# A change to a kernel

A Trainium2 kernel in raw Bass. Each change is traced through the code before it is run; then its result is given, and at the end why.

## The inputs

From the reference program:

~~~python
D_MODEL = 1024
BATCH = 1
SEQ = 128
DEPTH = 2
DEC_BATCH = 1
DEC_SEQ = 256
PAST_LEN = 128
GRID_W = 64
N_EVEN = (DEPTH + 1) // 2
N_ODD = DEPTH // 2
RMS_EPS = 1e-6
NEG_INF = -1e30
SSD_INNER = D_MODEL
SSD_HEADDIM = 64
SSD_HEADS = SSD_INNER // SSD_HEADDIM
SSD_GROUPS = 2
SSD_STATE = 128
SSD_CONV = 5
SSD_CHUNK = 128
SSD_XBC = SSD_INNER + 2 * SSD_GROUPS * SSD_STATE
HY_CH = D_MODEL
HY_ORDER = 2
HY_SHORT = 3
HY_BANDS = 16
HY_FEAT = 1 + 2 * HY_BANDS
HY_HID = 64
HY_MIN_DECAY = abs(math.log(1e-2) / 1.5)
HY_MAX_DECAY = abs(math.log(1e-2) / 0.3)
EVEN_IN = SSD_INNER + SSD_XBC + SSD_HEADS + 3 * HY_CH
EVEN_OUT = SSD_INNER + HY_CH
HEAD_DIM = 64
NA_HEADS = D_MODEL // 128
NA_WIDTH = NA_HEADS * HEAD_DIM
NA_WIN_R = 8
NA_WIN_C = 16
NA_QCB = 16
NA_KCB = NA_QCB + NA_WIN_C
MLA_HEADS = D_MODEL // 128
MLA_Q_RANK = D_MODEL // 4
MLA_KV_RANK = D_MODEL // 8
MLA_NOPE = 64
MLA_ROPE = 32
MLA_V = 64
MLA_QK = MLA_NOPE + MLA_ROPE
ROPE_FREQS = MLA_ROPE // 4
MOE_GROUPS = 4
~~~

The reference program's inputs, by name, type and shape:

~~~text
x_prompt: float32 [1, 128, 1024]
x_sample: float32 [1, 256, 1024]
state_ssd: float32 [1, 1, 2, 16, 64, 128]
cache_na_k: float32 [1, 1, 8, 128, 64]
cache_na_v: float32 [1, 1, 8, 128, 64]
cache_mla_ckv: float32 [1, 1, 128, 128]
cache_mla_krope: float32 [1, 1, 128, 32]
c: float32 [1, 1024]
c_ctx: float32 [1024]
w_ada: float32 [2, 1024, 6144]
b_ada: float32 [2, 6144]
norm_mix: float32 [2, 1024]
norm_ffn: float32 [2, 1024]
norm_final: float32 [1024]
ev_w_in: float32 [1, 1024, 5648]
ev_conv_w: float32 [1, 5, 1536]
ev_conv_b: float32 [1, 1536]
ssd_A_log: float32 [1, 2, 16]
ssd_dt_bias: float32 [1, 2, 16]
ssd_d: float32 [1, 16]
ssd_norm: float32 [1, 1024]
hy_conv_w: float32 [1, 3, 3072]
hy_conv_b: float32 [1, 3072]
hy_w1: float32 [1, 33, 64]
hy_b1: float32 [1, 64]
hy_w2: float32 [1, 64, 64]
hy_b2: float32 [1, 64]
hy_w3: float32 [1, 64, 4096]
hy_freq: float32 [1, 2, 64]
hy_bias: float32 [1, 2, 1024]
ev_w_out: float32 [1, 2048, 1024]
od_w_in: float32 [1, 1024, 1952]
mla_q_norm: float32 [1, 256]
mla_w_uq: float32 [1, 256, 768]
mla_kv_norm: float32 [1, 128]
mla_w_ukv: float32 [1, 128, 1024]
na_rel_bias: float32 [1, 8, 15, 31]
od_w_out: float32 [1, 1024, 1024]
moe_w_gr: float32 [2, 1024, 4]
moe_b_gr: float32 [2, 4]
moe_w_er: float32 [2, 1024, 32]
moe_b_er: float32 [2, 32]
moe_w_gate: float32 [2, 32, 1024, 256]
moe_w_up: float32 [2, 32, 1024, 256]
moe_w_down: float32 [2, 32, 256, 1024]
~~~

## The kernel

This version passes the check below. Parts that the changes do not touch are left out, as marked.

~~~python
from contextlib import ExitStack
import math
import numpy as np
import concourse.bass as bass
from concourse import mybir
F32 = mybir.dt.float32
I32 = mybir.dt.int32
BF16 = mybir.dt.bfloat16
ALU = mybir.AluOpType
ACT = mybir.ActivationFunctionType
AX_X = mybir.AxisListType.X
P = 128
D = 1024
KD = D // P
LP, LS = 128, 256
T = LP + LS
# ... lines 17 to 19 left out
HEADS, HDIM, STATE, GROUPS = 16, 64, 128, 2
# ... lines 21 to 24 left out
HY_TAPS, HY_HID, HY_FEAT, HY_BANDS = 3, 64, 33, 16
COL_XBC, COL_DT, COL_HY = D, D + XBC, D + XBC + HEADS
AH, AD = 8, 64
GRID_W, WIN_R, WIN_C = 64, 8, 16
ROPE = 32
QK = AD + ROPE
QR = 256
E, PERG, NG, HID = 32, 8, 4, 256
CAP = 64
# ... lines 34 to 41 left out
ROUNDS = T // CAP
BIG = 1e30
SLOT, NSLOT = 4096, 6
# ... lines 45 to 51 left out
    for kind in [("xbc",)] * 3 + [("z",)] * 2 + [("hy", q) for q in range(3) for _ in range(2)]:
# ... lines 53 to 74 left out
TURNS = [(kind, i, g) for kind in ("na", "ml") for g in range(AH // 2) for i in ("p", 0, 1)]
# ... lines 76 to 85 left out
def bank_plan():
# ... lines 87 to 98 left out
    def scaled(which, t, early="", own=(None, None)):
# ... lines 100 to 172 left out
        for t, bank in ((0, 6), (2, 7)):
# ... lines 174 to 231 left out
    def spread(l):
        job(("pick", l), "act", None, 7)
# ... lines 234 to 248 left out
    for c in range(8):
        job(("qk", c), "act", ("od", c // 4) if c % 4 == 3 else None)
# ... lines 251 to 266 left out
    for n in range(2):
        for a in range(2):
            job(("score", n, a), "act", None, 2 * n + a)
    for t in range(NT):
        job(("v", t), "act", ("od", 2) if t == 2 else None, (6, 7, 4)[t])
    for n in range(len(TURNS) + 1):
        if n + 2 < len(TURNS):
            for a in range(2):
                job(("score", n + 2, a), "act", None, (n + 2) % 2 * 2 + a)
        if n >= len(TURNS) - 1:
            job(("odout", 0, n - len(TURNS) + 1), "dve", None, n - len(TURNS) + 1)
        if n >= 1:
            job(("mixed", n - 1), "act", None, 6 + (n - 1) % 2)
# ... lines 280 to 298 left out
    at, held, banks, prior = 7, {}, [], []
    for i, (_, _, _, bank) in enumerate(PLAN):
# ... lines 301 to 310 left out
LAST_SCORES_NA = ("score", len(TURNS) // 2 - 1, 1)
LAST_MIXED = ("mixed", len(TURNS) - 1)
# ... lines 313 to 323 left out
assert max(NROWS) <= P
C_ID, C_LT, C_ONE, C_GT, C_LE, C_GE = (i * P for i in range(6))
NCST = 6 * P
def host_constants():
# ... lines 328 to 334 stand in the diff
        f = a[:, None] * (a[None, :] + 0.5) * th
        parts = [np.cos(f), -np.sin(f), np.cos(f).T / n, -np.sin(f).T / n]
        return np.stack([x.reshape(n // P, P, n).transpose(1, 0, 2).reshape(P, -1) for x in parts], 1)
    def halves(n):
        h = n // 2
        i = np.arange(h)
        even, odd = 2 * i, n - 1 - 2 * i
        a = np.arange(n, dtype=np.float64)[:, None]
        f = a * (even + 0.5) * math.pi / n
        filt = [np.cos(f)[0::2], np.cos(f)[1::2], -np.sin(f)[0::2], -np.sin(f)[1::2]]
        both = [(np.cos(x) + np.sin(x), np.cos(x) - np.sin(x))
# ... lines 346 to 348 left out
        return np.concatenate(filt + to + back, 1)
    dft_all = np.concatenate([dft(LP).reshape(P, -1), halves(LS)], 1).astype(np.float32)
    by_parity = np.concatenate([np.arange(0, LS, 2), np.arange(1, LS, 2)])
    def times(n):
        return np.linspace(0.0, 1.0, n)
    def feat(n):
        t = times(n)[:, None]
        w = 2.0 * math.pi * np.arange(n) / n
        bands = np.linspace(1e-4, HY_BANDS - 1, HY_BANDS)
        ang = w[:, None] * bands[None]
        return np.concatenate([t, np.cos(ang), -np.sin(ang)], -1).T
    feats = np.concatenate([feat(LP), feat(LS)[:, by_parity]], 1).astype(np.float32)
    deltas = np.linspace(abs(math.log(1e-2) / 1.5), abs(math.log(1e-2) / 0.3), D)
    t = np.concatenate([times(LP), times(LS)[by_parity]])
    decay = np.exp(-t[:, None] * deltas).astype(np.float32).reshape(NT, P, D)
    q = np.arange(LS) % GRID_W
    c0 = np.clip(q - WIN_C // 2, 0, GRID_W - WIN_C)
    ok = (q[None, :] >= c0[:, None]) & (q[None, :] < c0[:, None] + WIN_C)
    mask = np.where(ok, 0.0, -BIG).astype(np.float32).reshape(2, P, LS)[:, ::-1]
    nf = ROPE // 4
    inv = 10000.0 ** (-np.arange(nf) / nf)
    pos = np.stack([np.arange(LS) // GRID_W, np.arange(LS) % GRID_W])
    ang = pos[:, None, :] * inv[None, :, None]
    rope = np.stack([np.stack([np.cos(ang), np.cos(ang)], 1), np.stack([-np.sin(ang), np.sin(ang)], 1)])
    rope = np.tile(rope.reshape(2, ROPE, LS).transpose(1, 0, 2), (P // ROPE, 1, 1)).astype(np.float32)
    place = np.arange(CAP)
    spread = place % 8 * 8 + (place // 8 + place % 8) % 8
    slots = np.empty(T)
    for r in range(ROUNDS):
        slots[r * CAP + spread] = r * CAP + place
    slots = np.tile(slots, (P, 1)).astype(np.float32)
    entry = np.stack(np.broadcast_arrays((np.arange(NT) * P - 4096)[None, None, :], i[:, None, None] + 1, (np.arange(2) * T)[None, :, None]), -1)
    small = np.concatenate([np.tile(np.arange(ROUNDS) * CAP, (P, 1)), entry.reshape(P, -1), np.tile(8 - np.arange(8), (P, 1)),
                            np.where(i < HY_HID, 1, -1)[:, None]], 1).astype(np.float32)
# ... lines 383 to 389 stand in the diff
        sems = {}
        def S(name):
            if name not in sems:
                sems[name] = ctx.enter_context(nc.semaphore(name))
            return sems[name]
        def sb(name, shape, dt=F32):
            return ctx.enter_context(nc.sbuf_tensor(name, shape, dt))
        ring = sb("ring", [P, NSLOT * SLOT])
        xR = sb("xR", [P, NT, D])
# ... lines 399 to 406 left out
        small = sb("small", [P, ROUNDS + 6 * NT + PERG + 2 + NT])
        sgn, eps = small[:, -5:-4], small[:, -4:-3]
        counti = sb("counti", [P, 1], I32)
        ar = sb("arena", [P, 19744])
        psum = ctx.enter_context(nc.psum_tensor("bank", [P, 8, 512], F32))
        banks = [psum[:, i, :] for i in range(8)]
        gates_d = nc.dram_tensor("gates", (2, 2, 2, D), F32).ap()
        rows_d = [nc.dram_tensor("rows%d" % l, (T, D), F32).ap() for l in range(2)]
        outs_d = [nc.dram_tensor("expert_rows%d" % l, (2 * T, D), F32).ap() for l in range(2)]
        ident = cst[:, C_ID:C_ID + P]
        after, upto = cst[:, C_GT:C_GT + P], cst[:, C_LE:C_LE + P]
        before, since = cst[:, C_LT:C_LT + P], cst[:, C_GE:C_GE + P]
        ones = cst[:, C_ONE:C_ONE + P]
        def area(at, *shape):
            n = int(np.prod(shape))
            assert at + n <= 19744, (at, shape)
            v = ar[:, at:at + n]
            if len(shape) == 2:
                v = v.rearrange("p (a b) -> p a b", a=shape[0])
            if len(shape) == 3:
                v = v.rearrange("p (a b c) -> p a b c", a=shape[0], b=shape[1])
            return v
# ... lines 429 to 432 left out
        pick = scr[:, 512:536]
        ada_rows = rstdw[:, :]
        xn = {w: area(at, NT, D) for w, at in (("mix0", 8192), ("ffn0", 0), ("mix1", 14336), ("ffn1", 0))}
        unread = rstdw[:, 2 * P:4 * P].bitcast(BF16)
        nsum = scr[:, 618:624].rearrange("p (t h) -> p t h", t=NT)
        nrs = small[:, -3:]
        spare = scr[:, 511:512]
        gstage = area(14336, 2, 512)
        grows = (area(18432, D), area(2 * D, D))
# ... lines 442 to 444 left out
        xtok = area(7680, NT, D)
# ... lines 446 to 457 left out
        sent = area(15616, 4, D)
# ... lines 459 to 503 left out
        qT = area(0, 4, T)
        kT = area(1536, 4, 4 * P)
# ... lines 506 to 510 left out
        rope = area(8192, 2, LS)
# ... lines 512 to 517 left out
        vm = area(16384, 4, 512)
        ckto = area(18432, P)
        krto = area(18560, ROPE)
        ckctok = area(18592, P)
# ... lines 522 to 528 stand in the diff
        wqr = mla[:, 1024:1536].rearrange("p (k n) -> p k n", k=2)
        wk, wv = mla[:, 1536:2048], mla[:, 2048:2560]
        sqq = mla[:, 2560:3328].rearrange("p (k n) -> p k n", k=2)
        sqkv, rkv = mla[:, 3328:3712], mla[:, 3712:4096]
        nbias = ring[:, 4 * SLOT:5 * SLOT].rearrange("p (i h n) -> p i h n", i=2, h=AH)
# ... lines 534 to 536 left out
        qrot = heads_at[:, 0:2 * LS].rearrange("p (r n) -> p r n", r=2)
        oT = hT
# ... lines 539 to 541 left out
        ob, xsT, hidT = area(0, D), area(D, D), area(18528, HID)
        htok = area(3072, NT, D)
        onehots = [area(at, NT, T // 2).bitcast(BF16) for at in (18880, D)]
        rmask = area(18816, NT * E // 2).bitcast(BF16)
        rtok = area(18528, 3 * NT * E).bitcast(BF16).rearrange("p (c t e x) -> p c t e x", c=2, t=NT, x=3)
        rsc = area(0, D)
        ahead = [area(6144 + SLOT * i, SLOT) for i in range(3)]
        yg = [area(6144 + 2048 * t, 2, D) for t in range(NT)]
        gff_row, gfin_row = area(12288, 2, D)[0:1, :, :], area(2048, D)[0:1, :]
# ... lines 551 to 555 left out
        thr, entry = small[:, 0:ROUNDS], small[:, ROUNDS:ROUNDS + 6 * NT].rearrange("p (a x) -> p a x", x=3)
        tie = small[:, ROUNDS + 6 * NT:ROUNDS + 6 * NT + PERG]
# ... lines 558 to 575 left out
        def backwards(ap):
            step, n = ap.ap[-1]
            return bass.AP(ap.tensor, ap.offset + step * (n - 1), [*ap.ap[:-1], [-step, n]])
        done = S("pe_done")
        taken = {x: S(x + "_took") for x in ("act", "dve", "rows", "turn")}
        def full(eng, *name):
            eng.wait_ge(done, JOB[name] + 1)
        def took(eng, *name):
            i = JOB[name]
            if TAKER[i] == "none" and name[0] == "U":
                i += 1
            if TAKER[i] == "weighed":
                eng.wait_ge(S("weighed"), 2 * NT * name[1] + 4 * name[2] + name[3] + 1)
            elif TAKER[i] == "summed":
                eng.wait_ge(S("weighed"), 2 * NT * name[1] + 2 * name[2] + name[3] + 1)
            elif TAKER[i] in ("act_chunks", "dve_chunks"):
                chunk_taken(eng, TAKER[i][:3], int(name[1][-1]), 3)
            elif TAKER[i] == "first":
                first_taken(eng, name[3], 3)
            elif TAKER[i] != "none":
                eng.wait_ge(taken[TAKER[i]], RANK[i])
# ... lines 597 to 601 left out
        def bank(*name):
            return banks[BANK[JOB[name]]]
# ... lines 604 to 612 left out
        def block_source(b):
# ... lines 614 to 619 left out
            if b[0] == "hy":
                c0 = COL_HY + b[1] * D + b[2] * 512
# ... lines 622 to 648 left out
        def _(sp):
            for t in range(NT):
                src = A["x_prompt"][0] if t == 0 else A["x_sample"][0, (t - 1) * P:t * P, :]
                sp.dma_start(xR[:, t, :], src).then_inc(S("x_in"), 16)
            def static_load(k, first_after_experts):
                s = k % NSLOT
                if k == len(FIRST) - 1:
                    sp.wait_ge(done, JOB[LAST_SPEC_S] + 1)
                elif k == SSD_NEXT:
                    sp.wait_ge(done, JOB[("y", NT - 1, 3)] + 1)
                elif k >= NSLOT and not first_after_experts:
                    sp.wait_ge(done, LAST_USE[LOADS[k - NSLOT]] + 1)
                sp.dma_start(block_view(LOADS[k]), block_source(LOADS[k])).then_inc(S("full%d" % s), 16)
# ... lines 662 to 665 left out
            def halves(dst):
                return dst.rearrange("p (e m) -> p e m", e=2)
            def ahead_load(l, part):
                if l == 0:
                    sp.wait_ge(done, JOB[LAST_UTK if part == 0 else LAST_INV] + 1)
                else:
                    sp.wait_ge(done, JOB[LAST_MIXED] + 1)
                    sp.wait_ge(S("cache_out"), 64)
                sp.dma_start(halves(ahead[part]), expert_source(l, AHEAD, part)).then_inc(expert_sem(l, 2, part), 16)
            def first_load(l, m, part):
                s = 3 * m + part
                last = max(k for k in range(len(FIRST) if l == 0 else len(LOADS)) if k % NSLOT == s)
                if l == 0 and s == HY_SLOTS[0]:
# ... lines 679 to 684 stand in the diff
                    sp.wait_ge(S("wout_used"), LOADS[last][1] + 1)
                else:
                    sp.wait_ge(done, LAST_USE[LOADS[last]] + 1)
                sp.dma_start(halves(expert_place(m, part)), expert_source(l, m, part)).then_inc(expert_sem(l, m, part), 16)
            def late_load(l):
                sp.wait_ge(S("gather%d_0" % l), 16)
                sp.dma_start(halves(late), expert_source(l, 3, 0)).then_inc(expert_sem(l, 3, 0), 16)
            def next_load(l, used, n, b, pair, part):
                place = place_of(n, part, b)
                sp.wait_ge(S(("g_done%d", "gu_done%d", "down_done%d")[part] % l), used + 1)
                sp.dma_start(halves(expert_place(place, part)), expert_source(l, pair, part)).then_inc(expert_sem(l, place, part), 16)
            def expert_loads(l):
# ... lines 697 to 721 left out
                r = trips(sp, l)
                with sp.Fori(4, r - 2) as i:
# ... lines 724 to 732 left out
                sp.wait_ge(S("down_done%d" % l), len(PLACES[2]))
                sp.dma_start(halves(expert_place(2, 2)), expert_source(l, PAIRS - 2, 2)).then_inc(expert_sem(l, 2, 2), 16)
# ... lines 735 to 737 left out
            def row_loads(l, r):
                even, odd = sp.to_reg(16 * r), sp.to_reg(16 * r - 16)
                sp.wait_ge(S("stored%d_0" % l), even)
                sp.wait_ge(S("stored%d_1" % l), odd)
                src = outs_d[l].rearrange("(c t p) n -> t p c n", c=2, p=P)
                for h in range(2):
                    sp.dma_start(yg[0][:, :, wide(h)], src[0][:, :, wide(h)]).then_inc(S("yg0%d" % h), 16)
                for t in range(1, NT):
                    sp.dma_start(yg[t], src[t]).then_inc(S("yg%d" % t), 16)
            n1 = len(FIRST)
            first_k = LOAD_AT[("xbc", 0)]
            for k in range(n1 - 1):
                if k == first_k:
                    sp.dma_start(block_view(LOADS[k])[:, 0:4, :], block_source(LOADS[k])[:, 0:4, :]).then_inc(S("first_x_in"), 16)
                else:
                    static_load(k, False)
                if k + 1 == SSD_NEXT:
                    for l in range(2):
                        for c in range(2):
                            sp.dma_start(outs_d[l][c * T:(c + 1) * T, :], K["k_zero"]).then_inc(S("blank"), 16)
                if k == LOAD_AT[("ada", 0, 3)]:
                    sp.dma_start(block_view(("xbc", 0))[:, 4:8, :], block_source(("xbc", 0))[:, 4:8, :])\
# ... lines 760 to 762 left out
            for k in range(n1, len(LOADS)):
                s = k % NSLOT
                gone = 2 * r - (1 if s < 3 else 0)
                sp.wait_ge(S("down_done0") if s % 3 == 2 else S("gu_done0"), gone)
# ... lines 767 to 770 left out
        def _(pe):
# ... lines 772 to 779 left out
            def mm(out, lhsT, rhs, start, stop_):
                return nc.tensor.matmul(out, lhsT, rhs, start=start, stop=stop_, skip_group_check=True)
# ... lines 782 to 1010 left out
            def outputs(step, t, q):
# ... lines 1012 to 1015 left out
                for pair in range(2):
                    for term in range(2 if t else 1):
                        for side in range(2):
                            j = 2 * pair + side
                            o = ps[side * HDIM:(side + 1) * HDIM, pair * P:(pair + 1) * P]
                            hp = slice((4 * q + j) * HDIM, (4 * q + j + 1) * HDIM)
# ... lines 1022 to 1233 left out
            def moe(l):
# ... lines 1235 to 1344 left out
                ps = open_bank("pick", l)
# ... lines 1346 to 1360 left out
                took(pe, "pick", l)
# ... lines 1362 to 1404 left out
            for c in range(8):
                if c % 4 == 0:
                    arrived(("od", c // 4))
                project(("qk", c), block_view(("od", c // 4)), c % 4 * P, hT)
# ... lines 1409 to 1415 stand in the diff
                    ps = open_bank("ss", "kv")
                    pe.wait_ge(S("sq"), sq_base("kv") + 1)
                    mm(ps[:, 0:T], ones, sqkv, True, True).then_inc(done, 1)
            ps = open_bank("mctx")
# ... lines 1420 to 1444 left out
            ps = open_bank("ktok")
            took(pe, "qk", 7)
            for c in range(4):
# ... lines 1448 to 1454 stand in the diff
            def scores(n):
                kind, i, g = TURNS[n]
                q0 = 0 if i == "p" else LP + i * P
                ps = [open_bank("score", n, a) for a in range(2)]
                if kind == "na":
                    if n == 0:
                        took(pe, "kctx")
                    nk = P if i == "p" else LS + P
# ... lines 1463 to 1476 stand in the diff
                keys, nk = (slice(0, P), P) if i == "p" else (slice(P, 4 * P), 3 * P)
                for a in range(2):
                    hp = slice(a * AD, (a + 1) * AD)
                    mm(ps[a][:, 0:nk], qnT[hp, g, q0:q0 + P], knT[hp, g, keys], True, False)
                for a in range(2):
                    r, j = divmod(2 * g + a, P // ROPE)
                    rp = slice(j * ROPE, (j + 1) * ROPE)
                    nc.tensor.matmul(ps[a][:, 0:nk], qrT[rp, r, q0:q0 + P], krT[rp, keys], start=False, stop=True,
                                     tile_position=(j * ROPE, 0), skip_group_check=True).then_inc(done, 1)
            def turned(n):
                nk = 1 if TURNS[n][1] == "p" else 3
                pe.wait_ge(S("prob"), n + 1)
                for a in range(2):
                    ps = open_bank("turned", n, a)
                    for j in range(nk):
                        last = tr(ps[:, j * P:(j + 1) * P], prob[n % 3][:, a, j * P:(j + 1) * P])
                    last.then_inc(done, 1)
            def mixed(n):
                kind, i, g = TURNS[n]
                nk = 1 if i == "p" else 3
                ps = open_bank("mixed", n)
                for a in range(2):
                    took(pe, "turned", n, a)
                for j in range(nk):
                    for a in range(2):
                        hv = slice((2 * g + a) * AD, (2 * g + a + 1) * AD)
                        if kind == "na":
# ... lines 1504 to 1506 left out
                        last = mm(ps[a * AD:(a + 1) * AD, 0:P], v, probT[n % 2][:, a, j * P:(j + 1) * P], j == 0, j == nk - 1)
# ... lines 1508 to 1517 left out
            for n in range(len(TURNS) + 1):
# ... lines 1519 to 1524 left out
                if n >= 1:
                    mixed(n - 1)
# ... lines 1527 to 1532 left out
        def _(act):
            A_ = nc.scalar.activation
            def take_cst():
                act.dma_start(cst[:, :], K["k_cst"]).then_inc(S("cst_in"), 16)
            for i, tile in enumerate(ROWS):
                at = 0
                for name, n in tile:
# ... lines 1540 to 1542 left out
                    elif len(src.shape) == 2:
# ... lines 1544 to 1550 left out
            def root(which, width):
                full(act, "ss", which)
                A_(rstd, bank("ss", which)[:, 0:T], ACT.Sqrt, bias=eps[:, 0:1], scale=1.0 / width).then_inc(taken["act"], 1)
            squared = [0]
            def squares(t, h):
                A_(unread, xR[:, t, wide(h)], ACT.Square, scale=D ** -0.5, accum_out=nsum[:, t, h:h + 1]).then_inc(S("xsq"), 1)
# ... lines 1557 to 1564 left out
            def scale(which, t):
                act.wait_ge(S("xrs"), NT * NORMS.index(which) + t + 1)
                A_(xn[which][:, t, 0:512], xR[:, t, 0:512], ACT.Copy, scale=nrs[:, t:t + 1]).then_inc(S("xn0"), 1)
# ... lines 1568 to 1580 left out
            def ada(l, b0):
                if (l, b0 + 1) in ADA_ENDS:
# ... lines 1583 to 1585 left out
                    A_(ada_rows, bank("adaw", l, b0 + 1)[:, :], ACT.Copy).then_inc(taken["act"], 1)
# ... lines 1587 to 1621 left out
            for c in range(KX + 1):
                if c < KX:
# ... lines 1624 to 1628 left out
                    A_(cpad[:, c % 2, 2 * PAD + LP:2 * PAD + T], ps[:, LP:T], ACT.Copy).then_inc(taken["act"], 1)
                    ada_after("xbc", c)
                if c:
                    act.wait_ge(S("conv"), c)
                    A_(xbcT[:, c - 1, 0:LP], cacc[:, (c - 1) % 2, 0:LP], ACT.Silu)
                    A_(xbcT[:, c - 1, LP:T], cacc[:, (c - 1) % 2, LP + PAD:T + PAD], ACT.Silu).then_inc(S("xbc"), 1)
# ... lines 1635 to 1695 left out
            def pad_chunk(c):
# ... lines 1697 to 1699 left out
                A_(hpad[:, c % 2, 2 + LP:2 + T], ps[:, LP:T], ACT.Copy).then_inc(taken["act"], 1)
# ... lines 1701 to 1710 left out
            for c in range(3 * KD):
# ... lines 1712 to 1714 left out
                if ("hy", c // KD, c % KD) in F_AFTER:
                    i = F_AFTER[("hy", c // KD, c % KD)]
                    act.wait_ge(S("farg"), i + 1)
                    dst = h1[0:HY_HID, :] if i == 0 else hsP
                    src = farg[0:HY_HID, :] if i == 0 else farg
                    A_(dst, src, ACT.Sin).then_inc(S("fsin"), 1)
# ... lines 1721 to 1753 left out
            def moe(l):
                which, name = "ffn%d" % l, ("wout", "odout")[l]
                for t in range(NT):
# ... lines 1757 to 1763 left out
                    scale(which, t)
# ... lines 1765 to 1810 left out
                for t in range(1, NT):
                    A_(diag0[:, t, :], ident, ACT.Copy, scale=ysw[:, t:t + 1])
                full(act, "pick", l)
                A_(pick_slot, bank("pick", l)[:, 0:T].rearrange("p (t n) -> p t n", t=NT), ACT.Copy).then_inc(taken["act"], 1)
# ... lines 1815 to 1817 left out
                for h in range(2):
                    act.wait_ge(S("yg0%d" % h), 16 * (l + 1))
                    A_(yg[0][:, 0, wide(h)], yg[0][:, 0, wide(h)], ACT.Copy, scale=ysw[:, 0:1]).then_inc(S("first_choice"), 1)
# ... lines 1821 to 1828 left out
                if l == 0:
                    scale("mix1", 0)
                measure(1)
                if l == 0:
                    take_scaled("mix1", 0)
                    scale("mix1", 1)
                    measure(2)
                    scale("mix1", 2)
# ... lines 1837 to 1845 left out
            A_(krsum, bank("kr")[:, 0:T], ACT.Copy).then_inc(taken["act"], 1)
            took(act, "lat", 2)
            for k in range(2):
                A_(sqq[:, k, :], latT[:, k, :], ACT.Square).then_inc(S("sq"), 1)
# ... lines 1850 to 1857 stand in the diff
                if c == 2:
                    root("q", QR)
                    full(act, "ss", "kv")
                    A_(rkv, bank("ss", "kv")[:, 0:T], ACT.Sqrt, bias=eps[:, 0:1], scale=1.0 / P).then_inc(taken["act"], 1)
# ... lines 1862 to 1883 left out
            full(act, "kctx")
            A_(kT[:, :, T:T + P], bank("kctx")[:, :].rearrange("p (c n) -> p c n", c=4), ACT.Copy).then_inc(taken["act"], 1)
            took(act, "kctx")
            act.dma_start(outs[3][0, 0].rearrange("h t c -> t h c"), ktok.rearrange("p (h c) -> p h c", h=AH)).then_inc(S("cache_out"), 16)
# ... lines 1888 to 1894 stand in the diff
                for a in range(2):
                    A_(prob[b][:, a, 0:w], bank("score", n, a)[:, 0:w], ACT.Exp, bias=nrows[:, b, 1, a:a + 1], scale=scale,
                       accum_out=nrows[:, b, 2, a:a + 1]).then_inc(taken["act"], 1)
            def take_turned(n):
                w = (1 if TURNS[n][1] == "p" else 3) * P
                full(act, "turned", n, 0)
                if n >= 2:
                    full(act, "mixed", n - 2)
                A_(probT[n % 2][:, 0, 0:w], bank("turned", n, 0)[:, 0:w], ACT.Copy).then_inc(taken["turn"], 1)
            def take_mixed(n):
# ... lines 1905 to 1911 stand in the diff
                full(act, "v", t)
                A_(vtok[:, t, :], bank("v", t)[:, :], ACT.Copy).then_inc(taken["act"], 1)
            took(act, "v", 0)
            act.dma_start(outs[4][0, 0].rearrange("h t c -> t h c"), vtok[:, 0, :].rearrange("p (h c) -> p h c", h=AH)).then_inc(S("cache_out"), 16)
# ... lines 1916 to 1923 left out
            for t in range(NT):
                dst = outs[0][0] if t == 0 else outs[1][0, (t - 1) * P:t * P, :]
                for h in range(2):
                    act.wait_ge(S("fin%d" % t), h + 1)
                    act.dma_start(dst[:, wide(h)], xR[:, t, wide(h)]).then_inc(S("y_out"), 16)
# ... lines 1929 to 1931 left out
        def _(dve):
            TT, TS, STT = nc.vector.tensor_tensor, nc.vector.tensor_scalar, nc.vector.scalar_tensor_tensor
            COPY, RED = nc.vector.tensor_copy, nc.vector.tensor_reduce
            link = Chain(dve, "dve_chain")
            mult, add, sub = ALU.mult, ALU.add, ALU.subtract
            def col(name, i):
# ... lines 1938 to 1944 left out
            def ada(l, b0):
                if (l, b0 + 1) in ADA_ENDS:
                    first = ADA_ENDS[(l, b0 + 1)]
                    n = b0 + 2 - first
                    full(dve, "ada", l, b0 + 1)
                    bias = par[:, PAR["b_ada"] + l * 48 + 4 * first:PAR["b_ada"] + l * 48 + 4 * (first + n)]
                    sums = bank("ada", l, b0 + 1)[:, 0:8 * n].rearrange("p (m b v) -> p b m v", m=4, b=n)
# ... lines 1952 to 1963 left out
            def root(which, t):
# ... lines 1965 to 1968 left out
                if which != "final":
                    TS(xn[which][:, t, 512:D], xR[:, t, 512:D], nrs[:, t:t + 1], None, mult).then_inc(S("xn1"), 1)
# ... lines 1971 to 2059 left out
            def enter_state(d):
                dst = (1, 2)[d]
# ... lines 2062 to 2077 left out
            def state_terms(t, d):
# ... lines 2079 to 2082 left out
                for g in range(2):
# ... lines 2084 to 2086 left out
                    dst = ps if d else yoffs[t - 1][g]
# ... lines 2088 to 2125 left out
            def norm_product(k):
                STT(out=szT[:, k, :], in0=szT[:, k, :], scalar=col("ssd_norm", k), in1=rstd, op0=mult, op1=mult).then_inc(S("yn"), 1)
# ... lines 2128 to 2145 left out
            for c in range(3 * KD):
# ... lines 2147 to 2149 left out
                dst = (u0T, p1T, hyT)[q][:, k, :]
# ... lines 2151 to 2220 left out
            def prompt_gate(b, o):
                full(dve, "inv", b, o, 0, 0)
                dst = (p1T if o == 0 else hyT)[:, 4 * b:4 * b + 4, cols(0)]
                take(TT(dst, dst, by_chunk(bank("inv", b, o, 0, 0)[:, :]), mult))
            def sample_gate(b, o):
# ... lines 2226 to 2228 left out
                dst = (p1T if o == 0 else hyT)[:, 4 * b:4 * b + 4, :]
# ... lines 2230 to 2259 left out
            def moe(l):
# ... lines 2261 to 2325 left out
                link(RED(cm, cmp_[:, 1:ROUNDS], AX_X, add))
                COPY(counti[:, :], cm).then_inc(S("trips%d" % l), 1)
                tb, sf = rsc[:, 780:876], rsc[:, 876:972]
                def table(name, first, n):
# ... lines 2330 to 2332 left out
                    link(RED(tb[:, cs], ts[:, :, 0:2], AX_X, add))
# ... lines 2334 to 2338 left out
                link(RED(gs_, rsc_g.rearrange("p (t g) -> p t g", t=NT), AX_X, add))
# ... lines 2340 to 2365 left out
                for t in range(NT):
                    for e in range(2):
                        for c, dst in enumerate((pick_tok, pick_slot)):
                            i = NT * c + t
                            last = TS(dst[:, t, e * CAP:(e + 1) * CAP], slotrow[:, 0:CAP], last_pos[:, i:i + 1], last_w[:, 2 * i + e:2 * i + e + 1],
# ... lines 2371 to 2415 left out
                    take_scaled("mix1", 2)
                else:
                    combine(2, 1)
                    root("final", 1)
# ... lines 2420 to 2432 stand in the diff
                for a in range(2):
                    took(dve, "score", n, a)
                link(nc.vector.reciprocal(nrows[:, b, 3, :], nrows[:, b, 2, :]))
                for a in range(2):
                    last = TS(prob[b][:, a, 0:w], prob[b][:, a, 0:w], nrows[:, b, 3, a:a + 1], None, mult)
                last.then_inc(S("prob"), 1)
            def take_turned(n):
                w = (1 if TURNS[n][1] == "p" else 3) * P
                full(dve, "turned", n, 1)
                if n >= 2:
                    full(dve, "mixed", n - 2)
# ... lines 2444 to 2450 stand in the diff
            TT(krot, krot, sin, mult)
            link(TT(kr, kr, cos, mult))
            TT(kr, kr, krot, add).then_inc(S("roped"), 1)
# ... lines 2454 to 2456 left out
            for k in range(2):
                STT(out=latT[:, k, :], in0=latT[:, k, :], scalar=col("mla_q_norm", k), in1=rstd, op0=mult, op1=mult).then_inc(S("qn"), 1)
            took(dve, "ss", "kv")
            link(nc.vector.reciprocal(rkv, rkv))
            STT(out=ckvT[:, 0:T], in0=latT[:, 2, :], scalar=col("mla_kv_norm", 0), in1=rkv, op0=mult, op1=mult).then_inc(S("ckvn"), 1)
            took(dve, "qr", 1)
            full(dve, "qk", 7)
            qr = qrT[:, :, LP:T]
# ... lines 2465 to 2488 left out
        def _(pool):
            dma = pool.dma_start
            dma(small[:, 0:-4], K["k_small"]).then_inc(S("small_in"), 16)
            dma(pick, K["k_pick"]).then_inc(S("small_in"), 16)
            with nc.allow_non_contiguous_dma(reason="a few small parameters"):
                dma(d2[0:KD, :], A["ssd_d"][0].rearrange("(c h) -> c h", h=2)).then_inc(S("d2_in"), 16)
            nc.gpsimd.memset(wdtt, 0.0).then_inc(S("dt0"), 1)
            pool.wait_ge(S("dt0"), 1)
            dma(wdtt[:, :, 0:HEADS], A["ev_w_in"][0, :, COL_DT:COL_DT + HEADS].rearrange("(k p) n -> p k n", p=P)).then_inc(S("dtin"), 16)
            dma(brow, A["ssd_dt_bias"][0].partition_broadcast(P)).then_inc(S("dtin"), 16)
            dma(arow, A["ssd_A_log"][0].partition_broadcast(P)).then_inc(S("dtin"), 16)
            full(pool, "z", 0)
            for d in range(2):
                dma(stok[d], A["state_ssd"][0, 0, d].rearrange("(c h) q n -> (h q) c n", h=2)).then_inc(S("sinit_in"), 16)
# ... lines 2503 to 2509 left out
            def enter_state(d):
                src, dst, t = ((0, 1, 1), (3, 2, 2))[d]
                took(pool, "sinit", 1, 1)
                tot = wexp[:, t, 32 + d * HEADS:32 + (d + 1) * HEADS]
                nc.gpsimd.tensor_tensor(sent[:, dst, :].rearrange("p (h c) -> p h c", h=HEADS),
# ... lines 2515 to 2531 left out
            with nc.allow_non_contiguous_dma(reason="a few small parameters"):
                dma(dft, K["k_dft"]).then_inc(S("hyc_in"), 16)
                dma(w1t[0:HY_FEAT, :], A["hy_w1"][0]).then_inc(S("hyc_in"), 16)
                dma(featt[0:HY_FEAT, :], K["k_feat"]).then_inc(S("hyc_in"), 16)
                for j in range(2):
                    dma(w2t[0:HY_HID, j * HY_HID:(j + 1) * HY_HID], A["hy_w2"][0]).then_inc(S("hyc_in"), 16)
                for src, c, n in ((A["hy_b1"][0], 0, 1), (A["hy_freq"][0, 0], 1, 1), (A["hy_b2"][0], 2, 2), (A["hy_freq"][0, 1], 3, 2)):
                    for j in range(n):
                        dma(fpar[j * HY_HID:(j + 1) * HY_HID, c:c + 1], src.rearrange("(p o) -> p o", o=1)).then_inc(S("hyc_in"), 16)
            w3 = A["hy_w3"][0].rearrange("a (o d n) -> a d o n", o=2, d=2)
            for which, (block, b) in enumerate(((LOADS[HY_PARAMS[0]], 0), (LOADS[HY_PARAMS[1]], 1))):
# ... lines 2543 to 2552 left out
                dma(decay[b], K["k_decay"][:, :, b * 512:(b + 1) * 512].rearrange("t p n -> p t n")).then_inc(S("hypar%d_in" % which), 16)
# ... lines 2554 to 2566 left out
            def moe(l):
                took(pool, *(LAST_INV if l == 0 else LAST_SCORES_NA))
                def gate_row(v):
                    dma(grows[v], gates_d[l, 0, v].partition_broadcast(P)).then_inc(S("gates_in"), 16)
# ... lines 2571 to 2578 left out
                dma(wr[:, :, 0:NG], A["moe_w_gr"][l].rearrange("(k p) n -> p k n", p=P)).then_inc(sem, 16)
                dma(wr[:, :, NG:NG + E], A["moe_w_er"][l].rearrange("(k p) n -> p k n", p=P)).then_inc(sem, 16)
                dma(rbias[:, 0:NG], A["moe_b_gr"][l].partition_broadcast(P)).then_inc(sem, 16)
                dma(rbias[:, NG:NG + E], A["moe_b_er"][l].partition_broadcast(P)).then_inc(sem, 16)
                dma(slotrow, K["k_slots"]).then_inc(sem, 16)
                for dst, src in ((before16, before), (ones16, ones)):
                    nc.gpsimd.tensor_copy(dst, src)
# ... lines 2586 to 2626 left out
                dma(gff_row, gates_d[l, 1].unsqueeze(0)).then_inc(S("rows_gff_in"), 16)
                if l == 1:
                    dma(gfin_row, A["norm_final"].unsqueeze(0)).then_inc(S("rows_gff_in"), 16)
# ... lines 2630 to 2645 left out
            moe(0)
            pool.wait_ge(S("xup"), 5)
            pool.wait_ge(S("xup2"), 1)
            dma(kctok.rearrange("p (h c) -> p h c", h=AH), A["cache_na_k"][0, 0].rearrange("h t c -> t h c")).then_inc(S("nactx_in"), 16)
# ... lines 2650 to 2656 stand in the diff
            full(pool, "kr")
            wq = A["mla_w_uq"][0].rearrange("(k p) (h c) -> p k h c", p=P, h=AH)
            wkv = A["mla_w_ukv"][0].rearrange("p (h c) -> p h c", h=AH)
            for k in range(2):
                dma(wqr[:, k, :].rearrange("p (h c) -> p h c", h=AH), wq[:, k, :, AD:QK]).then_inc(S("wmla_in"), 16)
                dma(wqn[:, k, :].rearrange("p (h c) -> p h c", h=AH), wq[:, k, :, 0:AD]).then_inc(S("wmla_in"), 16)
            dma(wk.rearrange("p (h c) -> p h c", h=AH), wkv[:, :, 0:AD]).then_inc(S("wmla_in"), 16)
            dma(wv.rearrange("p (h c) -> p h c", h=AH), wkv[:, :, AD:2 * AD]).then_inc(S("wmla_in"), 16)
            def bias_load(i, h):
                tab = A["na_rel_bias"]
                for pr_ in range(2):
                    base = h * 465 + (6 - 2 * i + pr_) * 31 - (GRID_W - WIN_C)
                    src = bass.AP(tab.tensor, base, [[1, GRID_W], [31, LS // GRID_W], [1, GRID_W]])
                    dst = nbias[pr_ * GRID_W:(pr_ + 1) * GRID_W, i, h, :].rearrange("p (a c) -> p a c", a=LS // GRID_W)
                    dma(dst, src).then_inc(S("nbias"), 16)
            full(pool, "qk", 3)
# ... lines 2673 to 2679 stand in the diff
                    .then_inc(S("nmasked"), 1)
            moe(1)
_INS = ['x_prompt', 'x_sample', 'state_ssd', 'cache_na_k', 'cache_na_v', 'cache_mla_ckv', 'cache_mla_krope', 'c', 'c_ctx',
# ... lines 2683 to 2686 left out
_OUTS = [(1, LP, D), (1, LS, D), (1, 1, 2, HEADS, HDIM, STATE), (1, 1, AH, LP, AD), (1, 1, AH, LP, AD),
         (1, 1, LP, P), (1, 1, LP, ROPE)]
def kernel(**inputs):
# ... lines 2690 to 2695 left out
    for name in _INS:
        a = _np.ascontiguousarray(inputs[name])
        arrays[f"in_{name}_dram"] = a
        given[name] = nc.dram_tensor(f"in_{name}_dram", a.shape, _mybir.dt.from_np(a.dtype), kind="ExternalInput").ap()
    for name, a in host_constants().items():
        a = _np.ascontiguousarray(a)
        arrays[f"in_{name}_dram"] = a
        consts[name] = nc.dram_tensor(f"in_{name}_dram", a.shape, _mybir.dt.from_np(a.dtype), kind="ExternalInput").ap()
    for i, shape in enumerate(_OUTS):
        outs.append(nc.dram_tensor(f"out_{i}_dram", shape, _mybir.dt.float32, kind="ExternalOutput").ap())
# ... lines 2706 to 2708 left out
~~~

## The check

Each version is built for the chip and then run in the instruction-level simulator with its race detector on. The run must end, and the outputs must be finite and agree with the reference within bounds. A version can fail by a data race, a semaphore race, a deadlock, NaN or inf, wrong values, a read of memory that it has not written, or a refusal by the build. The simulator fills memory that was never written with NaN and refuses most reads of bytes that still belong to an earlier tile. The race detector takes semaphore waits and drains, with what follows from them, as order. Queue order serves between TensorE's matmuls and transposes, except in the row-tile case below; on another engine it does not order a compute instruction's write after an earlier compute instruction's read, whatever the distance. It also counts as data races, when nothing orders them, two engines on one PSUM bank and 32-partition quadrant, reads included; two matmuls from different row tiles of one tiling mode into one bank and quadrant; and two Pool instructions in which different Q7 cores both read or both write the same 16 partitions, the cores being counted from each operand's start partition. A wait on an engine's compute instruction covers its earlier compute instructions. Most reads of SBUF or PSUM bytes last written under another tensor's name are refused, padding included.

## Change 1, to the kernel above

~~~diff
--- before.py
+++ after.py
@@ -328,7 +328,6 @@
     i = np.arange(P)
     row, col = i[:, None], i[None, :]
     cst = np.concatenate([row == col, row < col, np.ones((P, P)), row > col, row <= col, row >= col], 1).astype(np.float32)
-    rev = (8 * (row + col == P - 1)).astype(np.float32)
     def dft(n):
         th = math.pi / n
         a = np.arange(n, dtype=np.float64)
@@ -383,7 +382,7 @@
     pick = (i[:, None] % 32 == np.arange(24)[None]).astype(np.float32)
     quad = (row % ROPE == col % ROPE).astype(np.float32)
     return {"k_quad": quad, "k_cst": cst, "k_dft": dft_all, "k_feat": feats, "k_decay": decay, "k_mask": mask, "k_rope": rope,
-            "k_slots": slots, "k_small": small, "k_rev": rev, "k_pick": pick, "k_zero": np.zeros((T, D), np.float32)}
+            "k_slots": slots, "k_small": small, "k_pick": pick, "k_zero": np.zeros((T, D), np.float32)}
 SWAP = [i ^ (ROPE // 4) for i in range(ROPE)]
 def build_kernel(nc, A, K, outs):
     with ExitStack() as ctx:
@@ -522,7 +521,6 @@
         krctok = area(18720, P // ROPE, ROPE)
         nrows = scr[:, 576:600].rearrange("p (b x a) -> p b x a", b=3, x=4)
         krot = area(18904, LS)
-        rev = area(19160, P)
         nmask = scr[:, 0:512].rearrange("p (i n) -> p i n", i=2)
         mla = ring[:, 3 * SLOT:4 * SLOT]
         wqn = mla[:, 0:1024].rearrange("p (k n) -> p k n", k=2)
@@ -679,6 +677,8 @@
                     sp.wait_ge(done, JOB[LAST_SPEC_S] + 1)
                 elif l == 0 and s == HY_LENT:
                     sp.wait_ge(done, JOB[LAST_INV] + 1)
+                elif l == 1 and s == 4:
+                    took(sp, *LAST_SCORES_NA)
                 elif l == 1 and s >= 3:
                     sp.wait_ge(done, JOB[(("vm", 3), LAST_SCORES_NA, LAST_MIXED)[s - 3]] + 1)
                 elif LAST_USE[LOADS[last]] is None:
@@ -1409,7 +1409,7 @@
                 if c == 0:
                     ps = open_bank("lat", 3)
                     took(pe, "kr")
-                    pe.wait_ge(S("nactx_in"), 16 * 6)
+                    pe.wait_ge(S("nactx_in"), 16 * 5)
                     mm(ps[:, 0:T], quad, krsum, True, True).then_inc(done, 1)
                 if c == 2:
                     sum_squares("q", sqq, 2)
@@ -1448,7 +1448,7 @@
                 last = tr(ps[:, c * P:(c + 1) * P], kT[:, c, 0:P])
             last.then_inc(done, 1)
             ps = open_bank("kctx")
-            pe.wait_ge(S("nactx_in"), 16 * 6)
+            pe.wait_ge(S("nactx_in"), 16 * 5)
             for c in range(4):
                 last = tr(ps[:, c * P:(c + 1) * P], kctok[:, c * P:(c + 1) * P])
             last.then_inc(done, 1)
@@ -1463,14 +1463,7 @@
                     k0 = 0 if i == "p" else LP
                     for a in range(2):
                         hp = slice(a * AD, (a + 1) * AD)
-                        last = mm(ps[a][:, 0:nk], qT[hp, g, q0:q0 + P], kT[hp, g, k0:k0 + nk], True, i == "p")
-                        if i == "p":
-                            last.then_inc(done, 1)
-                    if i != "p":
-                        if g == 0:
-                            pe.wait_ge(S("nmasked"), i + 1)
-                        for a in range(2):
-                            mm(ps[a][:, 0:LS], rev, nbias[:, i, 2 * g + a, :], False, True).then_inc(done, 1)
+                        mm(ps[a][:, 0:nk], qT[hp, g, q0:q0 + P], kT[hp, g, k0:k0 + nk], True, True).then_inc(done, 1)
                     return
                 if g == 0 and i == "p":
                     pe.wait_ge(S("roped"), 2)
@@ -1850,8 +1843,12 @@
             A_(sqkv, latT[:, 2, :], ACT.Square).then_inc(S("sq"), 1)
             for c in range(8):
                 full(act, "qk", c)
-                dst = qT[:, c, :] if c < 4 else kT[:, c - 4, 0:T]
-                A_(dst, bank("qk", c)[:, 0:T], ACT.Copy).then_inc(taken["act"], 1)
+                if c < 4:
+                    A_(qT[:, c, 0:LP], bank("qk", c)[:, 0:LP], ACT.Copy, scale=AD ** -0.5)
+                    A_(backwards(qT[:, c, LP:T].rearrange("p (i n) -> p i n", i=2)), bank("qk", c)[:, LP:T].rearrange("p (i n) -> p i n", i=2),
+                       ACT.Copy, scale=AD ** -0.5).then_inc(taken["act"], 1)
+                else:
+                    A_(kT[:, c - 4, 0:T], bank("qk", c)[:, 0:T], ACT.Copy).then_inc(taken["act"], 1)
                 if c == 0:
                     full(act, "lat", 3)
                     A_(krT[:, 0:T], bank("lat", 3)[:, 0:T], ACT.Copy).then_inc(taken["act"], 1)
@@ -1888,7 +1885,7 @@
             def exps(n):
                 kind, i, g = TURNS[n]
                 b, w = n % 3, (1 if i == "p" else 3) * P
-                scale = (AD if kind == "na" else QK) ** -0.5
+                scale = 1.0 if kind == "na" else QK ** -0.5
                 act.wait_ge(S("negm"), n + 1)
                 if n >= 3:
                     full(act, "turned", n - 3, 1)
@@ -1905,7 +1902,8 @@
                 kind, i, g = TURNS[n]
                 q0 = 0 if i == "p" else LP + i * P
                 full(act, "mixed", n)
-                A_(oT[:, (0 if kind == "na" else 4) + g, q0:q0 + P], bank("mixed", n)[:, 0:P], ACT.Copy).then_inc(taken["act"], 1)
+                dst = oT[:, (0 if kind == "na" else 4) + g, q0:q0 + P]
+                A_(backwards(dst) if kind == "na" and i != "p" else dst, bank("mixed", n)[:, 0:P], ACT.Copy).then_inc(taken["act"], 1)
             for n in range(2):
                 exps(n)
             for t in range(NT):
@@ -2420,13 +2418,24 @@
             def top_scores(n):
                 kind, i, g = TURNS[n]
                 b, w = n % 3, (1 if i == "p" else 3) * P
-                scale = (AD if kind == "na" else QK) ** -0.5
+                scale = 1.0 if kind == "na" else QK ** -0.5
                 for a in range(2):
                     full(dve, "score", n, a)
                 if n >= 3:
                     took(dve, "score", n - 3, 1)
                 b0 = BANK[JOB[("score", n, 0)]]
-                link(RED(nrows[:, b, 0, :], psum[:, b0:b0 + 2, 0:w], AX_X, ALU.max))
+                if kind == "na" and i != "p":
+                    if g == 0:
+                        dve.wait_ge(S("nmasked"), i + 1)
+                    link(RED(nrows[:, b, 1, :], psum[:, b0:b0 + 2, LS:w], AX_X, ALU.max))
+                    for a in range(2):
+                        sc = bank("score", n, a)[:, 0:LS]
+                        last = nc.vector.tensor_tensor_reduce(out=sc, in0=sc, in1=nbias[:, i, 2 * g + a, :], scale=1.0,
+                                                              scalar=nrows[:, b, 1, a:a + 1], op0=add, op1=ALU.max,
+                                                              accum_out=nrows[:, b, 0, a:a + 1])
+                    link(last)
+                else:
+                    link(RED(nrows[:, b, 0, :], psum[:, b0:b0 + 2, 0:w], AX_X, ALU.max))
                 TS(nrows[:, b, 1, :], nrows[:, b, 0, :], -scale, None, mult).then_inc(S("negm"), 1)
             def normalise(n):
                 b, w = n % 3, (1 if TURNS[n][1] == "p" else 3) * P
@@ -2444,7 +2453,7 @@
                 take(COPY(probT[n % 2][:, 1, 0:w], bank("turned", n, 1)[:, 0:w]))
             moe(0)
             took(dve, "lat", 3)
-            dve.wait_ge(S("nactx_in"), 16 * 6)
+            dve.wait_ge(S("nactx_in"), 16 * 5)
             cos, sin = rope[:, 0, :], rope[:, 1, :]
             kr = krT[:, LP:T]
             link(nc.vector.stream_shuffle(krot, kr, SWAP))
@@ -2650,7 +2659,6 @@
             dma(vctok.rearrange("p (h c) -> p h c", h=AH), A["cache_na_v"][0, 0].rearrange("h t c -> t h c")).then_inc(S("nactx_in"), 16)
             dma(nmask, K["k_mask"].rearrange("i p n -> p i n")).then_inc(S("nactx_in"), 16)
             dma(rope, K["k_rope"]).then_inc(S("nactx_in"), 16)
-            dma(rev, K["k_rev"]).then_inc(S("nactx_in"), 16)
             dma(quad, K["k_quad"]).then_inc(S("nactx_in"), 16)
             dma(ckctok, A["cache_mla_ckv"][0, 0]).then_inc(S("mctx_in"), 16)
             dma(krctok, A["cache_mla_krope"][0, 0].unsqueeze(1).to_broadcast([P, P // ROPE, ROPE])).then_inc(S("mctx_in"), 16)
@@ -2673,7 +2681,7 @@
             for i in range(2):
                 for h in range(AH):
                     bias_load(i, h)
-            pool.wait_ge(S("nactx_in"), 16 * 6)
+            pool.wait_ge(S("nactx_in"), 16 * 5)
             for i in range(2):
                 pool.wait_ge(S("nbias"), 16 * 2 * AH * 2)
                 nc.gpsimd.tensor_tensor(nbias[:, i], nbias[:, i], nmask[:, i, :].unsqueeze(1).to_broadcast([P, AH, LS]), ALU.add)\
~~~

### Trace

1. The hunks, in order.
- Host: `rev` (8 on the antidiagonal) and key `k_rev` go.
- SBUF: the `rev` view at arena 19160 goes.
- SP `first_load`: for l=1, s=4 the wait becomes `took(sp, *LAST_SCORES_NA)`.
- PE: two `nactx_in` waits go from 96 to 80.
- PE `scores`: "na" turns lose the `rev` × `nbias` matmul and the `nmasked` wait; each side's one matmul increments `done`.
- ACT: `qT` is written scaled by 1/8, with the sample blocks reversed.
- ACT `exps`: scale 1.0 for "na".
- ACT `take_mixed`: reversed destination for "na" sample turns.
- DVE `top_scores`: for "na" sample turns, a max over the context columns, then two `tensor_tensor_reduce` into PSUM, with the `nmasked` wait.
- DVE and Pool: `nactx_in` waits at 80; Pool loses the `rev` DMA.

2. Semaphore `nactx_in`. The Pool DMAs that increment it are kctok, vctok, nmask, rope and quad, 5 × 16 = 80; `rev` was the sixth. The printed waiters are PE at ("lat", 3), PE at "kctx", DVE before the shuffle, and Pool before masking, all now at 80. No printed 96 remains, so nobody waits for an increment that never comes.

3. Do the `done` counts stay in step with JOB? A sample turn formerly gave two increments from the `rev` matmuls, a=0 then a=1. Now `mm(..., True, True).then_inc(done, 1)` gives two in that order. A prompt turn also gives two, as before. The start flag is set on each matmul, and nothing accumulates afterwards, so the has_written bits leave nothing stale: the 384 columns fit in one 512-column bank. Sides a=0 and a=1 sit on different row tiles but in banks `2 * n + a`, distinct, so no row-tile clash arises.

4. Is the query order consistent? `bias_load` for i=0, pr_=0, partition p' starts at row 6 of the table, so it stands for query row 1 with column 63−p'. In general partition x carries query 127−x. The mask has `[:, ::-1]`, the same reversal. The new `qT` write views columns 128..383 as two runs of 128 and `backwards` gives offset +127 and step −1 in each, so score row x is query 127−x of block i. The slice `q0 = LP + i * P` takes exactly one such block. Keys and values stay in order. Output column x of "mixed" is query 127−x, and `backwards(dst)` puts it at 127−x. The prompt is not reversed at write or read. The orders agree.

5. Is the scaling consistent? Old: (q·k + 8·bias)/8. New: q/8·k + bias with exponent scale 1.0, and `-scale` is −1 in the TS. Prompt turns use the scaled q as well and scale 1.0. `kT` is written without scale, so the K cache output through `ktok` is untouched. "ml" turns use `qnT` and keep QK^-0.5.

6. The ACT `qT` pair: the first Copy has no increment, the second increments `taken["act"]` once, so RANK is unchanged. A wait on the second covers the first. Both read one bank after `full(act, "qk", c)`. The two write disjoint columns. A negative unit step is an ordinary signed step; the helper `backwards` existed before this change.

7. `top_scores`, n=1 (g=0, i=0, b=1): wait `nmasked` ≥ 1; RED over columns 256..383 of two banks into `nrows[:, 1, 1, :]`, linked. Then TTR a=0: in0 and out are bank columns 0..255, in1 is `nbias[:, 0, 0, :]` of 256, the scalar is the context max, and the accumulator goes to `nrows[:, 1, 0, 0]`. TTR a=1 touches the other bank and column 1. `link(last)` precedes the TS that reads row 0 and overwrites row 1, so both the read after write and the write after the scalar read are ordered. n=2 waits for `nmasked` ≥ 2. At n=4 (g=1, i=0, b=1) the masks are already in; the last "na" turn n=11 uses b=2 and heads 6 and 7.

8. Could RED into `nrows` row 1 overwrite a bias that ACT still reads? At n=4, `took(dve, "score", 1, 1)` waits for the second Exp of turn 1, and that covers the first; both read `nrows[:, 1, 1, :]`. For n<3 no earlier Exp reads the buffer. Ordered.

9. PSUM legality: the Trainium skill's PSUM page allows VectorE at most one PSUM tensor input and 4-byte writes. Here in0 is PSUM, in1 is SBUF and out is fp32. The instruction's per-partition scalar as the start of the max is not described there; read as the reduction's initial value, the result is max(context max, max of biased scores), the full-row maximum.

10. Could PSUM be touched by two engines at once? DVE rewrites the bank after `full` for both sides. ACT's Exp waits for `negm` n+1, incremented by the TS after the link. PE reuses the bank only after ACT's taking. DVE's access lies wholly between the two.

11. Lifetime of `nbias`, ring slot 4, 2·8·256 = 4096 columns: DVE now reads it last, at n=11. `done` for the last score would come before that read, so the old wait would not cover it. The new arm comes earlier in the elif chain than `s >= 3`, and waits for ACT's take of ("score", 11, 1), which follows `negm` 12 and so the TTRs. The load cannot overtake. Slots 3 and 5 keep their indices 0 and 2 of the tuple.

12. Removed PE wait on `nmasked`: does anything lean on it? PE no longer reads `nbias`. Pool's `nmask` read in `scr` is ordered before DVE's later work by the DVE wait itself, and before ACT's through `negm`. Deadlock check: Pool's masking depends on qk 3, the input DMAs and the bias loads, none on a score, so DVE's wait ends.

13. Values: masked entries are about −1e30 rather than −8e30; the maximum includes finite context scores, so Exp gives 0 there and no NaN.

14. Weighing: every new read has a writer and a wait. The riskiest new access is DVE's read of `nbias` against the expert load into slot 4, closed by `took(sp, *LAST_SCORES_NA)`. What remains open is the builder's acceptance of the AP scalar in `tensor_tensor_reduce`, and any unseen `nactx_in` count. The forecast is a pass.

Verdict before the run: it passes the check (chance of passing: 79 in 100).

### Result

The version passed the check. It also gave the right result on a Trainium2 chip.

## Why change 1 passed

A near version failed with a data race:

~~~text
RaceCondition: Single-core race (core 0)
WRITE(ring) without proper synchronization with prior op READ(ring) which is DVE instruction #725, but this WRITE is only synchronized with DVE instructions through #723. The current op is SDMA packets on HWDGE queue of SP (qSPDynamicHW) engines 0,1,2,3,4,5,6,7,8,9,10,11,12,13,14,15 (#107 on engine 0).
[cut]
~~~

From that version to this one:

~~~diff
--- before.py
+++ after.py
@@ -678,4 +678,6 @@
                 elif l == 0 and s == HY_LENT:
                     sp.wait_ge(done, JOB[LAST_INV] + 1)
+                elif l == 1 and s == 4:
+                    took(sp, *LAST_SCORES_NA)
                 elif l == 1 and s >= 3:
                     sp.wait_ge(done, JOB[(("vm", 3), LAST_SCORES_NA, LAST_MIXED)[s - 3]] + 1)
~~~

The risky place is ring slot 4. `nbias` views it, 2·8·256 = 4096 columns, and SP's `first_load` for `l == 1`, `s == 4` writes expert weights there. Before the change PE read `nbias`, so `done` at `LAST_SCORES_NA` covered the last read. Now `top_scores` reads it on DVE in `tensor_tensor_reduce`, after `full(dve, "score", n, a)`; that same `done` is therefore reached before the read.

`took(sp, *LAST_SCORES_NA)` waits for ACT's Exp of turn 11, side 1. That Exp waits for `negm` 12, raised by the TS after `link(last)`, hence after the last reduce.

The near version lacks only that arm and falls to the `done` wait. Its message says WRITE(ring) on SP's queue follows READ(ring) by DVE #725 but is ordered only through #723. The read is likely a bias reduce of turn 10 or 11: score 11 reuses the banks of score 9, whose Exp follows turn 9's maximum and with it the bias reduces up to turn 8 (turn 9 is a prompt turn and reads no bias), and no printed line orders SP after later ones. The message does not name the turn.

The deciding rule comes from the checker's message and the code: a load into a buffer must wait for its last reader when that reader is a compute instruction, and a semaphore raised before that read does not order it. Whether the near version would corrupt data on a chip was not run. This version gave the right result on the chip.

The trace in hindsight. The forecast was right. Step 11 decided it: it moved the last read of slot 4 to DVE at n=11, saw that `done` "would come before that read", and traced the new wait through `negm` 12 to the reduces. The near version's message confirms it.

Step 3 is false in one detail: "banks `2 * n + a`" holds for turns 0 and 1 only. Later turns use `(n + 2) % 2 * 2 + a`; the two sides still have distinct banks, so its conclusion stands.

Recounted and right: 24 turns, last "na" turn 11 with b=2 and heads 6 and 7, 4096 columns, query 127−x. The pass settles the doubts left in step 14: the builder accepted the per-partition scalar, and no unseen `nactx_in` count broke the run. It does not by itself settle step 9's reading of the scalar as the reduction's start, since a softmax shifted by the maximum of the biased scores alone could also give right values.

To carry over. When a change moves the last read of a reused buffer from one engine to another, check that the load which overwrites it waits on something raised after the new reader, not on the old reader's completion.
